# A change to a kernel

A Trainium2 kernel in Tile. Each change is traced through the code before it is run; then its result is given, and at the end why.

## The inputs

From the reference program:

~~~python
D_MODEL = 1024
BATCH = 1
SEQ = 512
DEPTH = 2
N_MIXERS = 3
N_MLA_LAYERS = (DEPTH + N_MIXERS - 1) // N_MIXERS
N_MLSTM_LAYERS = (DEPTH + N_MIXERS - 2) // N_MIXERS
N_RWKV_LAYERS = DEPTH // N_MIXERS
RMS_EPS = 1e-6
FFN_HIDDEN = 2816
MLA_HEADS = 8
MLA_Q_RANK = 512
MLA_KV_RANK = 256
MLA_NOPE = 128
MLA_ROPE = 64
MLA_V = 128
ROPE_THETA = 10000.0
Q_BLOCK = 128
MLSTM_HEADS = 8
MLSTM_QK = 64
MLSTM_V = 128
MLSTM_CONV = 4
MLSTM_CHUNK = 64
RWKV_HEAD = 64
RWKV_HEADS = D_MODEL // RWKV_HEAD
RWKV_DECAY_LORA = 64
RWKV_A_LORA = 64
RWKV_GATE_LORA = 128
RWKV_GN_EPS = 64e-5
kernel_name = 'hybrid_mla_mlstm_rwkv7_macaron'
F32 = jnp.float32
~~~

The reference program's inputs, by name, type and shape:

~~~text
x: float32 [1, 512, 1024]
positions: int32 [1, 512]
ffn_norm: float32 [2, 2, 1024]
ffn_w_gate: float32 [2, 2, 1024, 2816]
ffn_w_up: float32 [2, 2, 1024, 2816]
ffn_w_down: float32 [2, 2, 2816, 1024]
mix_norm: float32 [2, 1024]
final_norm: float32 [1024]
mla_w_a: float32 [1, 1024, 832]
mla_q_norm: float32 [1, 512]
mla_w_qb: float32 [1, 512, 1536]
mla_kv_norm: float32 [1, 256]
mla_w_kvb: float32 [1, 256, 2048]
mla_w_o: float32 [1, 1024, 1024]
ml_w_in: float32 [1, 1024, 3088]
ml_b_if: float32 [1, 16]
ml_conv_w: float32 [1, 4, 1024]
ml_conv_b: float32 [1, 1024]
ml_out_norm: float32 [1, 1024]
ml_w_o: float32 [1, 1024, 1024]
rw_mu: float32 [0, 6, 1024]
rw_w_r: float32 [0, 1024, 1024]
rw_w_k: float32 [0, 1024, 1024]
rw_w_v: float32 [0, 1024, 1024]
rw_w0: float32 [0, 1024]
rw_w1: float32 [0, 1024, 64]
rw_w2: float32 [0, 64, 1024]
rw_a0: float32 [0, 1024]
rw_a1: float32 [0, 1024, 64]
rw_a2: float32 [0, 64, 1024]
rw_g1: float32 [0, 1024, 128]
rw_g2: float32 [0, 128, 1024]
rw_k_k: float32 [0, 1024]
rw_k_a: float32 [0, 1024]
rw_r_k: float32 [0, 16, 64]
rw_ln_w: float32 [0, 1024]
rw_ln_b: float32 [0, 1024]
rw_w_o: float32 [0, 1024, 1024]
~~~

## The kernel

This version passes the check below. Parts that the changes do not touch are left out, as marked.

~~~python
from contextlib import ExitStack
import numpy as np
import concourse.bacc as bacc
import concourse.bass as bass
import concourse.tile as tile
from concourse import mybir
from concourse.bass_utils import run_bass_kernel_spmd
F32 = mybir.dt.float32
F32R = mybir.dt.float32r
BF16 = mybir.dt.bfloat16
I32 = mybir.dt.int32
AF = mybir.ActivationFunctionType
ALU = mybir.AluOpType
AX = mybir.AxisListType
P = 128
T = 512
D = 1024
ND = D // P
NT = T // P
NF = 22
H = 8
W = 1024
NU = NF // 2
NB = 2
ARENA = 28
LOADS = 2
AHEAD = 2
WARM = 36
EPS = 1e-6
V_FFN = 0
V_MIX = V_FFN + 4 * ND
V_FIN = V_MIX + 2 * ND
V_QN = V_FIN + ND
V_KVN = V_QN + 4
V_CONVW = V_KVN + 2
V_CONVB = V_CONVW + 4 * ND
V_BIF = V_CONVB + ND
V_ON = V_BIF + 1
V_END = V_ON + ND
class Trunk:
    def __init__(self, ctx, tc, t, out):
        self.tc, self.nc, self.t, self.out = tc, tc.nc, t, out
        self.const = ctx.enter_context(tc.tile_pool(name="const", bufs=1))
        self.wp = ctx.enter_context(tc.tile_pool(name="wp", bufs=3))
        self.tmp = ctx.enter_context(tc.tile_pool(name="tmp", bufs=8))
        self.small = ctx.enter_context(tc.tile_pool(name="small", bufs=2))
        self.ps = ctx.enter_context(tc.tile_pool(name="ps", bufs=6, space=bass.MemoryType.PSUM))
        self.ps2 = ctx.enter_context(tc.tile_pool(name="ps2", bufs=2, space=bass.MemoryType.PSUM))
        self.arena = ctx.enter_context(tc.tile_pool(name="arena", bufs=ARENA))
        self.x = [self.const.tile([P, T], F32, name=f"x{d}") for d in range(ND)]
        self.chunks, self.loads, self.loaded, self.split, self.made = [], [], [], [], {}
        self.first = 0
    def duo(self, name="pr", dt=F32R):
        return self.arena.tile([P, W], dt, name=name, tag="duo")
    def pair(self, name="pr"):
        d = self.duo(name)
        return d[:, :T], d[:, T:]
    def bank(self, name="mm"):
        return self.ps.tile([P, T], F32, name=name, tag="mm")
    def t512(self, name="t"):
        return self.tmp.tile([P, T], F32, name=name, tag="t")
    def load_later(self, name, step=W, pool=None, plus=None):
        self.loads.append((name, [(a, min(a + step, W)) for a in range(0, W, step)], pool, plus))
        return "load", len(self.loads) - 1
    def plan(self, name, n=W, src=None):
        if src is None:
            src = self.load_later(name)
            self.loads[-1] = name, [(0, n)], None, None
        self.chunks.append((name, n, src))
    def load_pieces(self):
        name, pieces, pool, plus = self.loads[len(self.loaded)]
        def row(name, *at):
            ap = self.t[name]
            for j in at:
                ap = ap[j]
            return ap
        ap = row(*name)
        raw = self.duo(pool, F32) if pool else self.wp.tile([P, W], F32, name="raw", tag="raw")
        self.loaded.append(raw)
        for a, b in pieces:
            self.nc.sync.dma_start(out=raw[:, a:b], in_=ap[:, a:b])
            yield
        if plus:
            self.nc.gpsimd.dma_start(out=raw, in_=row(*plus), accum_op=ALU.add)
    def load_to(self, n):
        while len(self.loaded) < min(n, len(self.loads)):
            list(self.load_pieces())
    def value(self, src):
        if src[0] == "load":
            self.first = max(self.first, src[1] + 1)
            self.load_to(self.first)
            return self.loaded[src[1]]
        if src[1] not in self.made:
            _, n, a, b, new = src
            a, b = self.value(a), self.value(b)
            t = self.duo("sum", F32) if new else b
            self.nc.vector.tensor_tensor(out=t, in0=a, in1=b, op=ALU.add)
            self.made[n] = t
        return self.made[src[1]]
    def split_pieces(self, pieces, ahead=True):
        _, n, src = self.chunks[len(self.split)]
        raw = self.value(src)
        hi = self.wp.tile([P, W], F32R, name="whi", tag="whi")
        lo = self.wp.tile([P, W], F32R, name="wlo", tag="wlo")
        self.split.append((hi, lo))
        for a, b in pieces or [(0, n)]:
            self.nc.scalar.copy(out=hi[:, a:b], in_=raw[:, a:b])
            self.nc.vector.tensor_tensor(out=lo[:, a:b], in0=raw[:, a:b], in1=hi[:, a:b].bitcast(F32),
                                         op=ALU.subtract)
            yield
        if ahead:
            self.load_to(self.first + LOADS)
    def split_next(self):
        if len(self.split) < len(self.chunks):
            list(self.split_pieces(None))
    def defer(self, n, step):
        self.later.append((self.used + n, step))
    def weights(self, *name):
        i = self.used
        assert self.chunks[i][0] == name, (self.chunks[i], name)
        self.used += 1
        for at in [x for x in self.later if x[0] <= self.used]:
            self.later.remove(at)
            at[1]()
        while len(self.split) <= min(i + AHEAD, len(self.chunks) - 1):
            self.split_next()
        hi, lo = self.split[i]
        return lambda c, n=P: (hi[:, c:c + n], lo[:, c:c + n])
    def mm3(self, out, lhs, rhs, start, stop):
        mm = self.nc.tensor.matmul
        mm(out, lhs[0], rhs[0], start=start, stop=False)
        mm(out, lhs[0], rhs[1], start=False, stop=False)
        mm(out, lhs[1], rhs[0], start=False, stop=stop)
    def mm3_(self, out, pairs, start, stop):
        for n, (a, b) in enumerate(pairs):
            self.nc.tensor.matmul(out, a, b, start=start and n == 0, stop=stop and n == len(pairs) - 1)
    def split_to(self, pr, src, scale=None):
        hi, lo = pr
        if scale is None:
            self.nc.scalar.copy(out=hi, in_=src)
            self.nc.vector.tensor_tensor(out=lo, in0=src, in1=hi.bitcast(F32), op=ALU.subtract)
        else:
            self.nc.scalar.activation(hi, src, AF.Identity, scale=scale)
            self.nc.vector.scalar_tensor_tensor(out=lo, in0=src, scalar=scale, in1=hi.bitcast(F32),
                                                op0=ALU.mult, op1=ALU.subtract)
    def project(self, w, bank):
        for k in range(ND):
            self.mm3(bank, w(k * P), self.xg[k], k == 0, k == ND - 1)
    def project2(self, w, bank):
        hi, lo = (a.rearrange("p (k m) -> p k m", k=ND)[:, :, 64:] for a in w(0, W))
        self.nc.scalar.copy(out=hi, in_=lo.bitcast(F32))
        for k in range(ND):
            for i in range(2):
                self.nc.tensor.matmul(bank, w(k * P)[0], self.xg[k][i], start=k + i == 0, stop=k + i == ND)
    def vec(self, c):
        return self.par[:, c:c + 1]
    def norm_begin(self, gcol):
        self.xg = [None] * ND
        self.gcol = gcol
        self.acc = self.small.tile([P, T], F32, name="acc", tag="acc", bufs=2)
        self.nacc = 0
    def norm_split(self, d):
        self.xg[d] = self.pair()
        self.split_to(self.xg[d], self.x[d], self.vec(self.gcol + d))
    def norm_square(self, d):
        self.square(self.acc, self.x[d], self.nacc == 0)
        self.nacc += 1
    def norm_tile(self, d):
        if self.gcol is not None:
            self.norm_split(d)
        self.norm_square(d)
    def square(self, acc, src, first):
        if first:
            self.nc.scalar.activation(acc, src, AF.Square)
        else:
            sq = self.t512("sq")
            self.nc.scalar.activation(sq, src, AF.Square)
            self.nc.vector.tensor_tensor(out=acc, in0=acc, in1=sq, op=ALU.add)
    def rstd(self, acc, n, times=None):
        st = self.ps2.tile([P, T], F32, name="st", tag="st")
        for q in range(NT):
            self.nc.tensor.matmul(st[:, q:q + 1], acc[:, q * P:(q + 1) * P], self.ones[:, 0:1], start=True, stop=True)
        ms = self.small.tile([P, NT], F32, name="ms", tag="ms")
# ... lines 184 to 188 left out
        r = self.small.tile([P, NT], F32, name="r", tag="r", bufs=6)
        self.nc.gpsimd.tensor_tensor(out=r, in0=ms, in1=self.mhalf[:, 0:NT], op=ALU.pow)
        return r
    def spread(self, r):
        hi = self.small.tile([P, NT], F32R, name="rh", tag="rh")
        lo = self.small.tile([P, NT], F32, name="rl", tag="rl")
        self.split_to((hi, lo), r)
        bc = self.ps2.tile([P, T], F32, name="bc", tag="st")
        for n, part in enumerate((hi.bitcast(F32), lo)):
            diag = self.tmp.tile([P, T], F32R, name="diag", tag="t")
# ... lines 199 to 204 left out
    def along(self, r, name="rb"):
        rb = self.small.tile([P, T], F32, name=name, tag="rb", bufs=2)
        self.nc.scalar.copy(out=rb, in_=self.spread(r))
        return rb
    def begin(self, gcol):
# ... lines 210 to 212 left out
        self.mhalf = self.const.tile([P, NT], F32, name="mhalf")
        nc.vector.memset(self.mhalf, -0.5)
        warm = self.small.tile([P, P], BF16, name="warm", tag="warm", bufs=1)
        nc.vector.memset(warm, 0.0)
        nc.scalar.copy(out=warm[:, 0:1], in_=warm[:, 1:2])
        idle = self.ps2.tile([P, T], F32, name="idle", tag="st")
        for i in range(WARM):
            nc.tensor.matmul(idle[:, 0:P], warm, warm, start=True, stop=True)
        self.par = self.const.tile([P, V_END], F32, name="par")
        nc.gpsimd.dma_start(out=self.par, in_=self.t["vecs"])
        cst = self.const.tile([P, self.t["cst"].shape[1]], F32, name="cst")
# ... lines 224 to 229 left out
        self.sign = cst[:, 4 * P + 1:4 * P + 2]
# ... lines 231 to 245 left out
    def constants(self):
        nc = self.nc
        self.onesr = self.const.tile([P, P], F32R, name="onesr")
        nc.scalar.copy(out=self.onesr, in_=self.ones)
        self.pick = self.const.tile([P, P + 40], F32R, name="pick")
        nc.gpsimd.memset(self.pick.bitcast(F32), 0.0)
        nc.gpsimd.memset(self.pick[:, 39:40].bitcast(F32), 1.0)
        self.selr = self.const.tile([P, 8], F32R, name="selr")
        nc.scalar.copy(out=self.selr, in_=self.sel)
        self.identb = self.const.tile([P, P], BF16, name="identb")
        nc.scalar.copy(out=self.identb, in_=self.ident)
        self.maskb = self.const.tile([P, P], BF16, name="maskb")
        nc.scalar.copy(out=self.maskb, in_=self.mask)
    def stats(self):
        while self.todo:
            self.norm_square(self.todo.pop(0))
        r = self.rstd(self.acc, D)
        return r, self.along(r)
    def normed_blocks(self, rb):
        nc = self.nc
        v = nc.vector
        ops = self.ops = {}
        def block(c, n):
            b = self.duo("xn", F32)
            for k in range(4):
                t = slice(n * 256, n * 256 + 256)
                v.scalar_tensor_tensor(out=b[:, k * 256:k * 256 + 256], in0=self.x[4 * c + k][:, t],
                                       scalar=self.vec(self.gcol_now + 4 * c + k), in1=rb[:, t],
                                       op0=ALU.mult, op1=ALU.mult)
            return b
        def split(p, b):
            ops[p] = self.duo(f"b{p}h"), self.duo(f"b{p}l")
            self.split_to(ops[p], b)
        b11 = block(0, 0)
        yield
        split(1, b11)
        yield
        b12 = block(0, 1)
        yield
        b22 = block(1, 1)
        yield
        t3 = self.duo("t3", F32)
        v.tensor_tensor(out=t3, in0=b22, in1=b12, op=ALU.subtract)
        v.tensor_tensor(out=b12, in0=b11, in1=b12, op=ALU.subtract)
        yield
        v.tensor_tensor(out=b11, in0=t3, in1=b11, op=ALU.add)
        split(6, b11)
        yield
        split(5, b12)
        yield
        split(7, t3)
        yield
        b21 = block(1, 0)
        yield
        split(2, b21)
        yield
        split(3, b22)
        yield
        v.tensor_tensor(out=b11, in0=b11, in1=b21, op=ALU.subtract)
        split(4, b11)
        yield
    def plain(self, f, j, half, xg, act):
        nc = self.nc
        g, u = self.bank("g"), self.bank("u")
        for k0 in range(0, ND, 4):
            w = self.weights("wgc", f, j, half, k0 // 4)
            for k in range(4):
                for b, o in ((g, 0), (u, P)):
                    self.mm3(b, w(k * 256 + o), xg[k0 + k], k0 + k == 0, k0 + k == ND - 1)
        if j + half == 0:
            if f == 0:
                self.constants()
            _, self.rb = self.stats()
            steps = self.normed_blocks(self.rb)
            for i in range(12):
                self.defer(1 + i // 2, lambda: next(steps))
        gr, ur = self.t512("gr"), self.t512("ur")
        nc.vector.tensor_tensor(out=gr, in0=g, in1=self.rb, op=ALU.mult)
        nc.vector.tensor_tensor(out=ur, in0=u, in1=self.rb, op=ALU.mult)
        nc.scalar.activation(gr, gr, AF.Silu)
        nc.vector.tensor_tensor(out=act, in0=gr, in1=ur, op=ALU.mult)
    def seven(self, act):
        nc = self.nc
        v = nc.vector
        HT = T // 2
        mm = nc.tensor.matmul
        def product(bank, p, first, last):
            w = self.weights("st", p)
            bh, bl = self.ops[p]
            for e in range(2):
                out = bank[:, e * HT:e * HT + HT]
                for k in range(4):
                    wh, wl = w(e * T + k * P)
                    b = slice(k * HT, k * HT + HT)
                    mm(out, wh, bh[:, b], start=first and e + k == 0, stop=False, skip_group_check=True)
                    mm(out, wh, bl[:, b], start=False, stop=False, skip_group_check=True)
                    mm(out, wl, bh[:, b], start=False, stop=last and e + k == 4, skip_group_check=True)
        def finish(c, dst):
            s = self.t512("sg")[:, :HT]
            nc.scalar.activation(s, c[:, :HT], AF.Silu)
            v.tensor_tensor(out=dst, in0=s, in1=c[:, HT:], op=ALU.mult)
        bx, by, bz, bw = (self.bank(n) for n in ("px", "py", "pz", "pw"))
        product(bx, 1, True, False)
        u2 = self.t512("u2")
        nc.scalar.copy(out=u2, in_=bx)
        product(by, 6, True, True)
        v.tensor_tensor(out=u2, in0=u2, in1=by, op=ALU.subtract)
        product(bz, 5, True, False)
        u4 = self.t512("u4")
        v.tensor_tensor(out=u4, in0=u2, in1=bz, op=ALU.add)
        product(bw, 7, True, False)
        v.scalar_tensor_tensor(out=u4, in0=bw, scalar=-1.0, in1=u4, op0=ALU.mult, op1=ALU.subtract)
        finish(u4, act[:, T + HT:])
        product(bx, 2, False, True)
        finish(bx, act[:, :HT])
        product(bz, 3, False, True)
        c12 = self.t512("c12")
        v.tensor_tensor(out=c12, in0=u2, in1=bz, op=ALU.add)
        finish(c12, act[:, HT:T])
        product(bw, 4, False, True)
        v.scalar_tensor_tensor(out=u2, in0=bw, scalar=-1.0, in1=u2, op0=ALU.mult, op1=ALU.subtract)
        finish(u2, act[:, T:T + HT])
    def ffn(self, f, next_gain):
        nc = self.nc
        xg = self.xg
        self.gcol_now = self.gcol
        acts, parts = [], []
        for j in range(NU):
            act = self.duo("act", F32)
            acts.append(act)
            if j < NB:
                for half in range(2):
                    self.plain(f, j, half, xg, act[:, half * T:half * T + T])
            else:
                self.seven(act)
        self.norm_begin(next_gain)
        def part(c):
            parts.append((self.duo("ah"), self.duo("al")))
            self.split_to(parts[c], acts[c])
        part(0)
        for h in range(2):
            banks = [self.bank(f"y{d}") for d in range(4)]
            ws = []
            if h and f == 0:
                steps = self.angles()
                for i in range(8):
                    self.defer(1 + i, lambda: next(steps))
            for c in range(NU):
                if h == 0 and c < NU - 1:
                    part(c + 1)
                ws.append(self.weights("wdn", f, h, c))
                a = [tuple(p[:, i * T:i * T + T] for p in parts[c]) for i in range(2)]
                if c < NU - 2:
                    for i in range(2):
                        for d in range(4):
                            self.mm3(banks[d], ws[-1](i * T + d * P), a[i], c + i == 0, False)
            for d in range(4):
                for i in range(4):
                    a = tuple(p[:, i % 2 * T:i % 2 * T + T] for p in parts[NU - 2 + i // 2])
                    self.mm3(banks[d], ws[-2 + i // 2](i % 2 * T + d * P), a, False, i == 3)
                x = self.x[4 * h + d]
                nc.vector.scalar_tensor_tensor(out=x, in0=banks[d], scalar=0.5, in1=x, op0=ALU.mult, op1=ALU.add)
                self.norm_tile(4 * h + d)
    def plan_ffn(self, f):
        for j in range(NB):
            for half in range(2):
                for k in range(2):
                    self.plan(("wgc", f, j, half, k))
        for j in range(NU - NB):
            a11, a21, a22, a12 = (("wgs", f, j, i) for i in range(4))
            s1 = self.load_later(a22, pool="sum", plus=a21)
            b11 = self.load_later(a11)
            s3 = self.load_later(a21, plus=a11)
            a11 = b11
            a12 = self.load_later(a12, pool="raw")
            a22 = self.load_later(a22)
            n = 2 * (f * NU + j)
            s2 = "sum", n, a11, s1, True
            s4 = "sum", n + 1, a12, s2, False
            for p, src in ((1, a11), (6, s2), (5, s1), (7, s3), (2, a12), (3, s4), (4, a22)):
                self.plan(("st", p), W, src)
        for h in range(2):
            for c in range(NU):
                self.plan(("wdn", f, h, c))
    def angles(self):
        nc = self.nc
        v = nc.vector
        pos = self.tmp.tile([P, T], I32, name="pos", tag="t")
        nc.gpsimd.dma_start(out=pos, in_=self.t["pos"].broadcast_to([P, T]))
        r = self.t512("r")
        v.tensor_scalar(r, pos, self.invf, None, ALU.mult)
        parts, rest = [], 2 * np.pi
        for _ in range(5):
            m, e = np.frexp(rest)
            c = float(np.ldexp(np.floor(np.ldexp(m, 12)), e - 12))
            parts.append(c)
            rest -= c
        big = 1.5 * 2.0 ** 23
        ns = []
        yield
        for bits in (20, 10, 0):
            n = self.t512("n")
            v.tensor_scalar(n, r, 0.5 / np.pi / 2.0 ** bits, big, ALU.mult, ALU.add)
            v.tensor_scalar(n, n, big, 2.0 ** bits, ALU.subtract, ALU.mult)
            for c in parts[:2]:
                v.scalar_tensor_tensor(out=r, in0=n, scalar=-c, in1=r, op0=ALU.mult, op1=ALU.add)
            ns.append(n)
            yield
        for c in parts[2:]:
            for n in ns:
                v.scalar_tensor_tensor(out=r, in0=n, scalar=-c, in1=r, op0=ALU.mult, op1=ALU.add)
            yield
        v.tensor_scalar(r, r, np.pi - 1e-6, -(np.pi - 1e-6), ALU.min, ALU.max)
        self.cos = self.small.tile([P, T], F32, name="cos", tag="hold", bufs=5)
        self.sin = self.small.tile([P, T], F32, name="sin", tag="hold", bufs=5)
        nc.scalar.activation(self.sin, r, AF.Sin, scale=self.sign)
        h = self.t512("h")
        nc.scalar.activation(h, r, AF.Sin, scale=0.5)
        v.tensor_tensor(out=h, in0=h, in1=h, op=ALU.mult)
        v.tensor_scalar(self.cos, h, -2.0, 1.0, ALU.mult, ALU.add)
        yield
    def rope(self, bank, cos, sin):
        nc = self.nc
        sw, t = self.t512("sw"), self.t512("t")
        for a in range(0, P, 32):
            b = a ^ 32
            nc.scalar.copy(out=sw[a:a + 32], in_=bank[b:b + 32])
        nc.vector.tensor_tensor(out=t, in0=bank, in1=cos, op=ALU.mult)
        nc.vector.tensor_tensor(out=sw, in0=sw, in1=sin, op=ALU.mult)
        nc.vector.tensor_tensor(out=t, in0=t, in1=sw, op=ALU.add)
        return t
    def halves(self, hi, lo, src):
        for (h, a), (l, _) in zip(hi, lo):
            self.nc.scalar.copy(out=h, in_=src[a])
            self.nc.vector.tensor_tensor(out=l, in0=src[a], in1=h.bitcast(F32), op=ALU.subtract)
    def scaled(self, pr, bank, by):
        t = self.t512("sc")
        self.nc.vector.tensor_tensor(out=t, in0=bank, in1=by, op=ALU.mult)
        self.split_to(pr, t)
    def mla(self, next_gain):
        nc = self.nc
        v = nc.vector
        xg = self.xg
        acc = [self.small.tile([P, T], F32, name=f"acc{i}", tag="acc", bufs=2) for i in range(2)]
        A, B = slice(0, 64), slice(64, P)
        def latent(i):
            b = self.bank("lat")
            self.project(self.weights("wa", i), b)
            return b
        def gained(b, a, col, first):
            f = self.t512("lat")
            nc.scalar.activation(f, b, AF.Identity, scale=self.vec(col))
            self.square(a, b, first)
            return f
        def normed(fs, by):
            prs = [self.pair() for _ in fs]
            for pr, f in zip(prs, fs):
                v.tensor_tensor(out=f, in0=f, in1=by, op=ALU.mult)
                self.split_to(pr, f)
            return prs
        def small(name):
            return self.small.tile([P, NT], F32, name=name, tag=name, bufs=1)
# ... lines 508 to 531 left out
        kns, qns, qrs, vs, outs = {}, {}, {}, {}, {}
        def project_k(p):
            chunk["kv"] = w = self.weights("wkv", p)
            for e in range(2):
                b = self.bank("kn")
                for k in range(2):
                    self.mm3(b, w(e * 256 + k * P), ckv[k], k == 0, k == 1)
                kns[2 * p + e] = self.pair()
                self.split_to(kns[2 * p + e], b)
# ... lines 541 to 553 left out
        def project_qn(p):
            w = self.weights("wqn", p)
            for e in range(2):
                b = self.bank("qn")
                for k in range(4):
                    self.mm3(b, w(e * T + k * P), cq[k], k == 0, k == 3)
                qns[2 * p + e] = self.pair()
                self.split_to(qns[2 * p + e], b)
        def project_qr(p):
            w = self.weights("wqr", p)
            b = self.bank("qr")
            for k in range(4):
                self.mm3(b, w(k * P), cq[k], k == 0, k == 3)
            qrs[p] = qr = self.pair()
            t = self.rope(b, self.cos, self.sin)
            self.halves([(qr[0][A], A), (qr[1][B], B)], [(qr[0][B], A), (qr[1][A], B)], t)
# ... lines 570 to 582 left out
        def scores(h):
# ... lines 584 to 586 left out
            for i in range(NT):
# ... lines 588 to 594 left out
                mx = self.small.tile([P, 3], F32, name="mx", tag="mx", bufs=6)
# ... lines 596 to 603 left out
        def turn(h):
            banks = [self.bank("pt"), self.bank("pt"), self.ps2.tile([P, T], F32, name="pt", tag="st")]
            for i in range(NT):
                for j in range(i + 1):
                    b, c = place[j]
                    c += (i - j) * P
                    nc.tensor.transpose(out=banks[b][:, c:c + P], in_=probs[h][i][:, j * P:(j + 1) * P],
                                        identity=self.ident)
            pts[h] = [self.pair() for _ in range(3)]
            for b, pr, n in zip(banks, pts[h], (512, 512, 256)):
                self.split_to((pr[0][:, :n], pr[1][:, :n]), b[:, :n])
        def mix(h):
            b = self.ps2.tile([P, T], F32, name="o", tag="st")
# ... lines 617 to 626 left out
            self.split_to(outs[h], b)
        def out(part, i):
            self.mix_out("wo", part, i, outs)
        fill = [[(project_v, 2)], [(project_qr, 2)], [(project_qn, 2)],
# ... lines 631 to 646 left out
    def plan_mla(self):
        for i in range(7):
            self.plan(("wa", i))
        def kv(p):
            self.plan(("wkv", p))
        def q(p):
            self.plan(("wqr", p), 512)
            self.plan(("wqn", p))
        kv(0), kv(1), kv(2), q(0), q(1), q(2), kv(3), q(3)
        for part in range(2):
            for i in range(4):
                self.plan(("wo", part, i))
    def mlstm(self, next_gain):
        nc = self.nc
        v, s = nc.vector, nc.scalar
        xg = self.xg
# ... lines 663 to 667 left out
        A, B = slice(0, 64), slice(64, P)
        def conv(i):
            b = self.bank("qk")
            self.project(self.weights("wqk", i), b)
            p, y = self.t512("p"), self.t512("conv")
            v.tensor_tensor(out=p, in0=b, in1=rb, op=ALU.mult)
            v.tensor_scalar(y, p, self.vec(V_CONVW + 3 * ND + i), self.vec(V_CONVB + i), ALU.mult, ALU.add)
            for j in range(1, 4):
                v.scalar_tensor_tensor(out=y[:, j:], in0=p[:, :T - j], scalar=self.vec(V_CONVW + (3 - j) * ND + i),
                                       in1=y[:, j:], op0=ALU.mult, op1=ALU.add)
            s.activation(y, y, AF.Silu)
            pr = self.pair()
            if i < 4:
                qz = self.pair("qz")
                for z, e, o in ((qz[0], A, B), (qz[1], B, A)):
                    nc.gpsimd.memset(z[o].bitcast(F32), 0.0)
                    s.copy(out=z[e], in_=y[e])
                s.copy(out=pr[0][B], in_=y[A])
                s.copy(out=pr[1][A], in_=y[B])
                v.tensor_tensor(out=pr[0][A], in0=y[A], in1=qz[0][A].bitcast(F32), op=ALU.subtract)
                v.tensor_tensor(out=pr[1][B], in0=y[B], in1=qz[1][B].bitcast(F32), op=ALU.subtract)
                pr = pr + qz
            else:
                self.halves([(pr[0][A], A), (pr[1][B], B)], [(pr[0][B], A), (pr[1][A], B)], y)
            qk[i] = pr
        vs = {}
        def values(half):
            banks = [self.bank("v") for _ in range(NT)]
            for c in range(4):
# ... lines 697 to 707 left out
        tiles = lambda a: a.rearrange("p (a b) -> p a b", a=NT)
        def turn(bank, c, src, row=0):
            n, m = src.shape
            nc.tensor.transpose(out=bank[0:m, c:c + n], in_=src, identity=self.ident[row:row + n, row:row + n])
        def small(name, n=32):
            return self.small.tile([P, n], F32, name=name, tag=name, bufs=1)
# ... lines 714 to 741 left out
        em = self.small.tile([P, T], F32, name="em", tag="rb", bufs=2)
# ... lines 743 to 764 left out
        ws, sums, nums, ys, sg, acc, which = {}, {}, {}, {}, {}, {}, {}
# ... lines 766 to 779 left out
        def spread(rows, h):
            b = self.ps2.tile([P, T], F32, name="spread", tag="st")
            nc.tensor.matmul(b, self.selr[:, h:h + 1].broadcast_to([P, P]), rows, start=True, stop=True)
            return b
        def decay(h):
            q, k = qk[h // 2], qk[4 + h // 2][h % 2]
            br = spread(rows, h)
            banks = [self.bank("s") for _ in range(3)]
            for i in range(NT):
                b, c = place[i]
                key = slice(i * P, (i + 1) * P)
                self.mm3_(banks[b][:, c:c + T - i * P],
                          [(k[:, key], q[2 + h % 2][:, i * P:]), (k[:, key], q[h % 2][:, i * P:])], True, True)
            dg = self.t512("dg")
            v.tensor_tensor(out=tiles(dg), in0=tiles(br), in1=self.maskT[:, None, :].broadcast_to([P, NT, P]),
                            op=ALU.add)
            dw = [self.t512("dw") for _ in range(3)]
            for i in range(NT):
                for j in range(i, NT):
                    b, c = place[i]
                    c += (j - i) * P
                    src = dg if i == j else br
                    w = which[i, j] + h
                    s.activation(dw[b][:, c:c + P], src[:, j * P:(j + 1) * P], AF.Exp, bias=cols[:, w:w + 1])
            ws[h] = []
            for b, n in zip(range(3), (512, 512, 256)):
                v.scalar_tensor_tensor(out=dw[b][:, :n], in0=banks[b][:, :n], scalar=0.125, in1=dw[b][:, :n],
                                       op0=ALU.mult, op1=ALU.mult)
                pr = self.pair()
                self.split_to((pr[0][:, :n], pr[1][:, :n]), dw[b][:, :n])
                ws[h].append(pr)
            for i in range(1, NT):
                b, c = place[i]
                n = T - i * P
                v.tensor_tensor(out=dw[0][:, i * P:], in0=dw[0][:, i * P:], in1=dw[b][:, c:c + n], op=ALU.add)
            sums[h] = self.pair()
            self.split_to(sums[h], dw[0])
        def gate(h):
            b = self.bank("og")
            self.project(self.weights("wog", h), b)
            sg[h] = self.small.tile([P, T], F32, name="sg", tag="hold", bufs=5)
            v.tensor_tensor(out=sg[h], in0=b, in1=rb, op=ALU.mult)
            s.activation(sg[h], sg[h], AF.Sigmoid)
            if h in nums:
                gain(h)
        def gain(h):
            v.scalar_tensor_tensor(out=sg[h], in0=sg[h], scalar=self.vec(V_ON + h), in1=nums.pop(h),
                                   op0=ALU.mult, op1=ALU.mult)
        def mix(h):
            num = self.bank("num")
            first, last = h % 4 == 0, h % 4 == 3
            if first:
                acc["rows"] = self.ps2.tile([P, T], F32, name="rows", tag="st")
# ... lines 833 to 848 left out
            def squares():
                self.mm3_(acc["rows"], [(row(32 + h), pr[0]), (row(32 + h), pr[1])], False, last)
            return squares
        def factors(half, squares):
            for f in squares:
                f()
# ... lines 855 to 860 left out
            v.scalar_tensor_tensor(out=a[g8], in0=sq[g8], scalar=1.0 / P, in1=n[g8],
                                   op0=ALU.mult, op1=ALU.add)
            yield
            ab = self.bank("ab")
            for j in range(NT):
                turn(ab, 8 * j, a[g8, j * P:(j + 1) * P])
            fc, fp = small("fc", 16), small("fp", 16)
            s.copy(out=tiles(fc), in_=tiles(ab[:, 0:32])[:, :, 4 * half:4 * half + 4])
            nc.gpsimd.tensor_tensor(out=fp, in0=fc, in1=self.mhalf[:, 0:1].broadcast_to([P, 16]), op=ALU.pow)
            yield
            fb = self.bank("fb")
            for j in range(NT):
                turn(fb, j * P, fp[:, 4 * j:4 * j + 4])
            self.split_to((frows[0:4], frows[32:36]), fb[0:4])
            yield
        def gated(h):
            v.tensor_tensor(out=sg[h], in0=spread(frows, h % 4), in1=sg[h], op=ALU.mult)
            ys[h] = self.pair()
            self.split_to(ys[h], sg[h])
        def out(part, i):
            self.mix_out("wo2", part, i, ys)
        def gates(p):
            gate(2 * p)
            gate(2 * p + 1)
        def decays(p):
            decay(2 * p)
            decay(2 * p + 1)
# ... lines 888 to 893 left out
        for p in range(3):
            a, b = 2 * p, 2 * p + 1
            conv(p + 5)
            gate(a + 2)
            pending = [mix(a), mix(b)]
            if p == 1:
                steps = factors(0, pending)
                for i in (1, 2, 4):
                    self.defer(i, lambda: next(steps))
                values(1)
                for i in range(4):
                    gated(i)
            if p != 2:
                gate(b + 2)
            if p != 1:
                for f in pending:
                    f()
            decay(a + 2)
            conv(p + 2) if p < 2 else out(0, 0)
            decay(b + 2)
        gate(7)
        pending = [mix(6), mix(7)]
        steps = factors(1, pending)
        for i in range(3):
            self.defer(1, lambda: next(steps))
            out(0, 1 + i)
        for i in range(4, 8):
            gated(i)
        self.norm_begin(next_gain)
        for i in range(4):
            out(1, i)
    def mix_out(self, name, part, i, src):
        w = self.weights(name, part, i)
        for j in range(2):
            b = self.bank("y")
            for k in range(4):
                self.mm3(b, w((j * 4 + k) * P), src[part * 4 + k], k == 0, k == 3)
            d = 2 * i + j
            self.nc.vector.tensor_tensor(out=self.x[d], in0=b, in1=self.x[d], op=ALU.add)
            if part:
                self.norm_tile(d)
    def plan_mlstm(self):
        self.plan(("wig",))
        def qk(i):
            self.plan(("wqk", i))
            self.plan(("wqk", 4 + i))
        def values(half):
            for c in range(4):
                self.plan(("wvm", half, c))
        def gates(*hs):
            for h in hs:
                self.plan(("wog", h))
        qk(0)
        values(0)
# ... lines 948 to 955 left out
        gates(6)
        self.plan(("wo2", 0, 0))
        gates(7)
        for i in range(1, 8):
            self.plan(("wo2", i // 4, i % 4))
    def finish(self):
        nc = self.nc
        rb = self.spread(self.rstd(self.acc, D))
        for d in range(ND):
            o = self.t512("o")
            nc.vector.scalar_tensor_tensor(out=o, in0=self.x[d], scalar=self.vec(V_FIN + d), in1=rb,
                                           op0=ALU.mult, op1=ALU.mult)
            nc.sync.dma_start(out=self.out[d * P:(d + 1) * P, :], in_=o)
    def run(self, phases):
        gains = {"f0": V_FFN, "f1": V_FFN + ND, "f2": V_FFN + 2 * ND, "f3": V_FFN + 3 * ND,
                 "a": V_MIX, "m": V_MIX + ND, "end": None}
        for p in phases:
            if p[0] == "f":
                self.plan_ffn(int(p[1]))
            elif p == "a":
                self.plan_mla()
            else:
                self.plan_mlstm()
        self.begin(gains[phases[0]])
        if phases[0] != "f0":
            self.constants()
            list(self.angles())
        for p, q in zip(phases, phases[1:] + ["end"]):
            if p[0] == "f":
                self.ffn(int(p[1]), gains[q])
            elif p == "a":
                self.mla(gains[q])
            else:
                self.mlstm(gains[q])
        self.finish()
INV_FREQ = [
    1, 0.749894202, 0.562341332, 0.421696514,
# ... lines 993 to 1000 left out
def layout(i):
    i = {k: np.asarray(v) for k, v in i.items()}
    c = np.ascontiguousarray
    a = {"xT": c(i["x"][0].T), "pos": c(i["positions"])}
    gu = np.stack([i["ffn_w_gate"].reshape(4, D, NF, P), i["ffn_w_up"].reshape(4, D, NF, P)])
    pairs = gu.reshape(2, 4, 2, 4, P, 2, NU, P)
    a["wgc"] = c(pairs[:, :, :, :, :, :, :NB].transpose(1, 6, 5, 2, 4, 3, 0, 7)).reshape(4, NB, 2, 2, P, W)
    blocks = pairs[..., NB:, :].transpose(1, 6, 5, 2, 4, 0, 3, 7)
    blocks = blocks.reshape(4, NU - NB, 4, P, W)
    a["wgs"] = c(blocks[:, :, [0, 2, 3, 1]])
    dn = i["ffn_w_down"].reshape(4, 2, NU, P, 2, T)
    a["wdn"] = c(dn.transpose(0, 4, 2, 3, 1, 5)).reshape(4, 2, NU, P, W)
    def tiles(w):
        ki, m = w.shape[0] // P, w.shape[1] // P
        return w.reshape(ki, P, m, P).transpose(2, 1, 0, 3).reshape(m, P, ki * P)
    wa = i["mla_w_a"][0]
    q, kv, pe = wa[:, :512], wa[:, 512:768], wa[:, 768:]
    a["wa"] = c(tiles(np.concatenate([kv, pe, pe, q], 1)))
    wkv = i["mla_w_kvb"][0].reshape(2, P, 4, 2, 2, P)
    a["wkv"] = c(np.concatenate([wkv[:, :, :, :, 0].transpose(2, 1, 3, 0, 4).reshape(4, P, 512),
                                 wkv[:, :, :, :, 1].transpose(2, 1, 0, 3, 4).reshape(4, P, 512)], 2))
    wq = i["mla_w_qb"][0].reshape(4, P, 4, 2, 192)
    a["wqn"] = c(wq[..., :P].transpose(2, 1, 3, 0, 4)).reshape(4, P, W)
    a["wqr"] = c(wq[..., P:].transpose(2, 1, 0, 3, 4)).reshape(4, P, 512)
    def wout(w):
        return c(w.reshape(2, 4, P, 4, 2, P).transpose(0, 3, 2, 4, 1, 5)).reshape(2, 4, P, W)
    a["wo"] = wout(i["mla_w_o"][0])
    a["wo2"] = wout(i["ml_w_o"][0])
# ... lines 1029 to 1033 left out
    a["wqk"] = c(tiles(wi[:, :1024]))
    a["wvm"] = c(wi[:, 1024:2048].reshape(4, 2, P, 2, T).transpose(3, 0, 2, 1, 4)).reshape(2, 4, P, W)
    a["wog"] = c(tiles(wi[:, 2048:3072]))
    def cols(v):
        return v.reshape(-1, P).T
    bif = np.zeros((P, 1), np.float32)
    bif[0:8, 0], bif[32:40, 0] = i["ml_b_if"][0, :8], i["ml_b_if"][0, 8:]
# ... lines 1041 to 1046 left out
    invf = np.tile(np.array(INV_FREQ, np.float32), 4)[:, None]
    sign = np.tile(np.repeat(np.array([-1, 1], np.float32), 32), 2)[:, None]
    sel = np.concatenate([np.eye(32, 8), np.eye(96, 8)]).astype(np.float32)
    a["cst"] = c(np.concatenate([ident, ones, later, later.T, invf, sign, sel], 1))
    return a
PHASES = ["f0", "a", "f1", "f2", "m", "f3"]
def build(arrays, phases=PHASES):
    nc = bacc.Bacc("TRN2", target_bir_lowering=False, num_devices=1)
    t = {n: nc.dram_tensor("in_" + n, v.shape, mybir.dt.from_np(v.dtype), kind="ExternalInput").ap()
         for n, v in arrays.items()}
    out = nc.dram_tensor("outT", (D, T), F32, kind="ExternalOutput").ap()
    with tile.TileContext(nc) as tc, ExitStack() as ctx:
        Trunk(ctx, tc, t, out).run(phases)
    return nc
def kernel(**inputs):
    arrays = layout(inputs)
    nc = build(arrays)
    r = run_bass_kernel_spmd(nc, [{"in_" + n: v for n, v in arrays.items()}], core_ids=[0])
    return np.ascontiguousarray(np.asarray(r.results[0]["outT"]).T).reshape(1, T, D)
~~~

## The check

Each version is built for the chip and then run in the instruction-level simulator with its race detector on. The run must end, and the outputs must be finite and agree with the reference within bounds. A version can fail by a data race, a semaphore race, a deadlock, NaN or inf, wrong values, a read of memory that it has not written, or a refusal by the build. The simulator fills memory that was never written with NaN and refuses most reads of bytes that still belong to an earlier tile. Tile gives a tile its slot at its first write; tiles of one tag take their slots in the order in which the code first writes them, while other ready work may be reordered; a deadlock over slots is found when the kernel is built.

## Change 1, to the kernel above

~~~diff
--- before.py
+++ after.py
@@ -22,8 +22,9 @@
 W = 1024
 NU = NF // 2
 NB = 2
+DC = 3
 ARENA = 28
-LOADS = 2
+LOADS = 4
 AHEAD = 2
 WARM = 36
 EPS = 1e-6
@@ -47,7 +48,8 @@
         self.ps = ctx.enter_context(tc.tile_pool(name="ps", bufs=6, space=bass.MemoryType.PSUM))
         self.ps2 = ctx.enter_context(tc.tile_pool(name="ps2", bufs=2, space=bass.MemoryType.PSUM))
         self.arena = ctx.enter_context(tc.tile_pool(name="arena", bufs=ARENA))
-        self.x = [self.const.tile([P, T], F32, name=f"x{d}") for d in range(ND)]
+        self.xx = [self.const.tile([P, 2, T], F32, name=f"xx{d}") for d in range(ND // 2)]
+        self.x = [self.xx[d // 2][:, d % 2] for d in range(ND)]
         self.chunks, self.loads, self.loaded, self.split, self.made = [], [], [], [], {}
         self.first = 0
     def duo(self, name="pr", dt=F32R):
@@ -67,23 +69,29 @@
             src = self.load_later(name)
             self.loads[-1] = name, [(0, n)], None, None
         self.chunks.append((name, n, src))
+    def row(self, name, *at):
+        ap = self.t[name]
+        for j in at:
+            ap = ap[j]
+        return ap
     def load_pieces(self):
         name, pieces, pool, plus = self.loads[len(self.loaded)]
-        def row(name, *at):
-            ap = self.t[name]
-            for j in at:
-                ap = ap[j]
-            return ap
-        ap = row(*name)
+        ap = self.row(*name)
         raw = self.duo(pool, F32) if pool else self.wp.tile([P, W], F32, name="raw", tag="raw")
         self.loaded.append(raw)
         for a, b in pieces:
             self.nc.sync.dma_start(out=raw[:, a:b], in_=ap[:, a:b])
             yield
         if plus:
-            self.nc.gpsimd.dma_start(out=raw, in_=row(*plus), accum_op=ALU.add)
+            self.nc.gpsimd.dma_start(out=raw, in_=self.row(*plus), accum_op=ALU.add)
     def load_to(self, n):
         while len(self.loaded) < min(n, len(self.loads)):
+            list(self.load_pieces())
+    def load_ahead(self):
+        while len(self.loaded) < min(self.first + LOADS, len(self.loads)):
+            if self.loads[len(self.loaded)][2] is None:
+                if sum(at[2] is None for at in self.loads[self.first:len(self.loaded)]) == 2:
+                    break
             list(self.load_pieces())
     def value(self, src):
         if src[0] == "load":
@@ -91,7 +99,7 @@
             self.load_to(self.first)
             return self.loaded[src[1]]
         if src[1] not in self.made:
-            _, n, a, b, new = src
+            _, n, a, b, new = src[:5]
             a, b = self.value(a), self.value(b)
             t = self.duo("sum", F32) if new else b
             self.nc.vector.tensor_tensor(out=t, in0=a, in1=b, op=ALU.add)
@@ -108,8 +116,10 @@
             self.nc.vector.tensor_tensor(out=lo[:, a:b], in0=raw[:, a:b], in1=hi[:, a:b].bitcast(F32),
                                          op=ALU.subtract)
             yield
+        if src[0] == "sum" and len(src) == 6:
+            self.nc.gpsimd.dma_start(out=raw, in_=self.row(*src[5]), accum_op=ALU.add)
         if ahead:
-            self.load_to(self.first + LOADS)
+            self.load_ahead()
     def split_next(self):
         if len(self.split) < len(self.chunks):
             list(self.split_pieces(None))
@@ -304,7 +314,7 @@
         v.tensor_tensor(out=b11, in0=b11, in1=b21, op=ALU.subtract)
         split(4, b11)
         yield
-    def plain(self, f, j, half, xg, act):
+    def plain(self, f, j, half, xg, outs):
         nc = self.nc
         g, u = self.bank("g"), self.bank("u")
         for k0 in range(0, ND, 4):
@@ -323,8 +333,8 @@
         nc.vector.tensor_tensor(out=gr, in0=g, in1=self.rb, op=ALU.mult)
         nc.vector.tensor_tensor(out=ur, in0=u, in1=self.rb, op=ALU.mult)
         nc.scalar.activation(gr, gr, AF.Silu)
-        nc.vector.tensor_tensor(out=act, in0=gr, in1=ur, op=ALU.mult)
-    def seven(self, act):
+        nc.vector.tensor_tensor(out=outs, in0=gr, in1=ur, op=ALU.mult)
+    def seven(self, outs):
         nc = self.nc
         v = nc.vector
         HT = T // 2
@@ -355,57 +365,160 @@
         v.tensor_tensor(out=u4, in0=u2, in1=bz, op=ALU.add)
         product(bw, 7, True, False)
         v.scalar_tensor_tensor(out=u4, in0=bw, scalar=-1.0, in1=u4, op0=ALU.mult, op1=ALU.subtract)
-        finish(u4, act[:, T + HT:])
+        finish(u4, outs[3])
         product(bx, 2, False, True)
-        finish(bx, act[:, :HT])
+        finish(bx, outs[0])
         product(bz, 3, False, True)
         c12 = self.t512("c12")
         v.tensor_tensor(out=c12, in0=u2, in1=bz, op=ALU.add)
-        finish(c12, act[:, HT:T])
+        finish(c12, outs[1])
         product(bw, 4, False, True)
         v.scalar_tensor_tensor(out=u2, in0=bw, scalar=-1.0, in1=u2, op0=ALU.mult, op1=ALU.subtract)
-        finish(u2, act[:, T:T + HT])
+        finish(u2, outs[2])
     def ffn(self, f, next_gain):
-        nc = self.nc
+        v = self.nc.vector
         xg = self.xg
         self.gcol_now = self.gcol
-        acts, parts = [], []
+        acts, slabs = [], []
         for j in range(NU):
-            act = self.duo("act", F32)
-            acts.append(act)
+            g, i = divmod(j - DC, 4)
+            if j < DC:
+                acts.append(self.duo("act", F32))
+                outs = [acts[j][:, i * 256:i * 256 + 256] for i in range(4)]
+            else:
+                if i == 0:
+                    slabs.append([self.duo("slab", F32) for _ in range(4)])
+                outs = [a[:, i * 256:i * 256 + 256] for a in slabs[g]]
             if j < NB:
                 for half in range(2):
-                    self.plain(f, j, half, xg, act[:, half * T:half * T + T])
+                    self.plain(f, j, half, xg, acts[j][:, half * T:half * T + T])
             else:
-                self.seven(act)
+                self.seven(outs)
+            if i == 3 and j > DC:
+                b11, b12, _, b22 = slabs[g]
+                v.tensor_tensor(out=b12, in0=b22, in1=b12, op=ALU.subtract)
+                v.tensor_tensor(out=b12, in0=b12, in1=b11, op=ALU.add)
         self.norm_begin(next_gain)
-        def part(c):
+        self.down_plain(f, acts, self.operands(slabs))
+        self.down_seven(slabs)
+    def down_plain(self, f, acts, steps):
+        parts = []
+        for act in acts:
             parts.append((self.duo("ah"), self.duo("al")))
-            self.split_to(parts[c], acts[c])
-        part(0)
+            self.split_to(parts[-1], act)
+        for i in range(20):
+            self.defer(1 + i if i < 6 else 2 * i - 3, lambda: next(steps, None))
+        if f == 0:
+            angles = self.angles()
+            for i in range(8):
+                self.defer(2 + 2 * i, lambda: next(angles))
         for h in range(2):
             banks = [self.bank(f"y{d}") for d in range(4)]
             ws = []
-            if h and f == 0:
-                steps = self.angles()
-                for i in range(8):
-                    self.defer(1 + i, lambda: next(steps))
-            for c in range(NU):
-                if h == 0 and c < NU - 1:
-                    part(c + 1)
+            for c in range(DC):
                 ws.append(self.weights("wdn", f, h, c))
                 a = [tuple(p[:, i * T:i * T + T] for p in parts[c]) for i in range(2)]
-                if c < NU - 2:
+                if c < DC - 1:
                     for i in range(2):
                         for d in range(4):
                             self.mm3(banks[d], ws[-1](i * T + d * P), a[i], c + i == 0, False)
             for d in range(4):
-                for i in range(4):
-                    a = tuple(p[:, i % 2 * T:i % 2 * T + T] for p in parts[NU - 2 + i // 2])
-                    self.mm3(banks[d], ws[-2 + i // 2](i % 2 * T + d * P), a, False, i == 3)
+                for i in range(2):
+                    self.mm3(banks[d], ws[-1](i * T + d * P), a[i], False, i == 1)
                 x = self.x[4 * h + d]
-                nc.vector.scalar_tensor_tensor(out=x, in0=banks[d], scalar=0.5, in1=x, op0=ALU.mult, op1=ALU.add)
-                self.norm_tile(4 * h + d)
+                v = self.nc.vector
+                v.scalar_tensor_tensor(out=x, in0=banks[d], scalar=0.5, in1=x, op0=ALU.mult, op1=ALU.add)
+    def operands(self, slabs):
+        v = self.nc.vector
+        self.ops = {}
+        def split(p, g, b):
+            self.ops[p, g] = self.duo(f"b{p}h"), self.duo(f"b{p}l")
+            self.split_to(self.ops[p, g], b)
+        def less(g, b):
+            v.tensor_tensor(out=b, in0=slabs[g][1], in1=b, op=ALU.subtract)
+        for g in range(2):
+            b11, t2, b21, b22 = slabs[g]
+            split(1, g, b11)
+            yield
+            split(6, g, t2)
+            yield
+            split(3, g, b22)
+            less(g, b22)
+            yield
+            split(5, g, b22)
+            yield
+        for g in range(2):
+            b11, t2, b21, b22 = slabs[g]
+            less(g, b11)
+            split(7, g, b11)
+            yield
+            split(2, g, b21)
+            yield
+        for g in range(2):
+            less(g, slabs[g][2])
+            split(4, g, slabs[g][2])
+            yield
+    def down_seven(self, slabs):
+        nc = self.nc
+        v = nc.vector
+        HT = T // 2
+        mm = nc.tensor.matmul
+        def product(banks, p, c, first=True, last=True):
+            w = self.weights("dn", p)
+            bh, bl = self.ops[p, c // 2]
+            for j in range(2):
+                k = (c % 2 * 2 + j) * HT
+                bh_, bl_ = bh[:, k:k + HT], bl[:, k:k + HT]
+                begin, end = first and c + j == 0, last and c == 3 and j == 1
+                for m in range(4):
+                    out = banks[m // 2][:, m % 2 * HT:m % 2 * HT + HT]
+                    wh, wl = w(j * T + m * P)
+                    mm(out, wh, bh_, start=begin and m % 2 == 0, stop=False, skip_group_check=True)
+                    mm(out, wh, bl_, start=False, stop=False, skip_group_check=True)
+                    mm(out, wl, bh_, start=False, stop=end and m % 2 == 1, skip_group_check=True)
+        two = lambda a: a.rearrange("p (a b) -> p a b", a=2)
+        def add(half, n, src, sign):
+            for b in range(2):
+                x = self.xx[2 * half + b][:, :, n * HT:n * HT + HT]
+                v.scalar_tensor_tensor(out=x, in0=two(src[b]), scalar=sign, in1=x, op0=ALU.mult, op1=ALU.add)
+        def banks(name):
+            return [self.bank(name) for _ in range(2)]
+        bx, by, bz = banks("dx"), banks("dy"), banks("dz")
+        bv = [self.ps2.tile([P, T], F32, name="dv", tag="st") for _ in range(2)]
+        for c in range(5):
+            if c < 4:
+                product(bx, 1, c)
+                product(by, 6, c)
+                product(bz, 5, c)
+            if c:
+                product(bv, 3, c - 1)
+        xs = [self.t512("xs") for _ in range(2)]
+        for b in range(2):
+            nc.scalar.activation(xs[b], bx[b], AF.Identity, scale=0.5)
+        u2 = [self.t512("u2") for _ in range(2)]
+        for b in range(2):
+            v.scalar_tensor_tensor(out=u2[b], in0=by[b], scalar=-0.5, in1=xs[b], op0=ALU.mult, op1=ALU.add)
+        u4 = [self.t512("u4") for _ in range(2)]
+        for b in range(2):
+            v.scalar_tensor_tensor(out=u4[b], in0=bz[b], scalar=0.5, in1=u2[b], op0=ALU.mult, op1=ALU.add)
+        add(0, 1, bv, 0.5)
+        add(0, 1, u4, 1.0)
+        add(0, 0, xs, 1.0)
+        add(1, 1, u4, -1.0)
+        add(1, 0, u2, -1.0)
+        bw, bx = banks("dw"), banks("dx")
+        for c in range(4):
+            product(bw, 7, c, last=False)
+            product(bx, 2, c)
+        add(1, 1, bw, -0.5)
+        add(0, 0, bx, 0.5)
+        for d in range(4):
+            self.norm_tile(d)
+        for c in range(4):
+            product(bw, 4, c, first=False)
+        add(1, 0, bw, -0.5)
+        for d in range(4, 8):
+            self.norm_tile(d)
     def plan_ffn(self, f):
         for j in range(NB):
             for half in range(2):
@@ -425,8 +538,25 @@
             for p, src in ((1, a11), (6, s2), (5, s1), (7, s3), (2, a12), (3, s4), (4, a22)):
                 self.plan(("st", p), W, src)
         for h in range(2):
-            for c in range(NU):
+            for c in range(DC):
                 self.plan(("wdn", f, h, c))
+        sums = []
+        for c in range(5):
+            if c < 4:
+                a11, a21, a22, a12 = (("wds", f, i, c) for i in range(4))
+                s1 = self.load_later(a22, pool="sum", plus=a21)
+                a11 = self.load_later(a11)
+                sums.append(("sum", ("dn", f, c), a11, s1, True, a12))
+                for p, src in ((1, a11), (6, sums[c]), (5, s1)):
+                    self.plan(("dn", p), W, src)
+            if c:
+                self.plan(("dn", 3), W, ("sum", ("dn", f, c - 1)))
+        for c in range(4):
+            a11, a21, a22, a12 = (("wds", f, i, c) for i in range(4))
+            self.plan(("dn", 7), W, self.load_later(a21, pool="sum", plus=a11))
+            self.plan(("dn", 2), W, self.load_later(a12))
+        for c in range(4):
+            self.plan(("dn", 4), W, self.load_later(("wds", f, 2, c)))
     def angles(self):
         nc = self.nc
         v = nc.vector
@@ -905,10 +1035,13 @@
                     gated(i)
             if p != 2:
                 gate(b + 2)
-            if p != 1:
+            if p == 0:
                 for f in pending:
                     f()
             decay(a + 2)
+            if p == 2:
+                for f in pending:
+                    f()
             conv(p + 2) if p < 2 else out(0, 0)
             decay(b + 2)
         gate(7)
@@ -1009,7 +1142,9 @@
     blocks = blocks.reshape(4, NU - NB, 4, P, W)
     a["wgs"] = c(blocks[:, :, [0, 2, 3, 1]])
     dn = i["ffn_w_down"].reshape(4, 2, NU, P, 2, T)
-    a["wdn"] = c(dn.transpose(0, 4, 2, 3, 1, 5)).reshape(4, 2, NU, P, W)
+    a["wdn"] = c(dn[:, :, :DC].transpose(0, 4, 2, 3, 1, 5)).reshape(4, 2, DC, P, W)
+    blocks = dn[:, :, DC:].reshape(4, 2, 4, 2, P, 2, T).transpose(0, 5, 1, 2, 4, 3, 6).reshape(4, 4, 4, P, W)
+    a["wds"] = c(blocks[:, [0, 2, 3, 1]])
     def tiles(w):
         ki, m = w.shape[0] // P, w.shape[1] // P
         return w.reshape(ki, P, m, P).transpose(2, 1, 0, 3).reshape(m, P, ki * P)
~~~

### Trace

1. The diff, in order.
- Constants: `DC = 3` is new and `LOADS` goes from 2 to 4. `ARENA` stays 28.
- `self.xx`: four [P, 2, T] tiles replace eight [P, T] tiles, and `self.x[d]` becomes a view.
- `row` becomes a method. `load_ahead` replaces `load_to(self.first + LOADS)`. It touches tag "raw" in `wp` (3 slots) and tag "duo" (28 slots).
- `value` takes `src[:5]`. `split_pieces` adds an accumulating DMA into a sum.
- `plain` and `seven` write into `outs`. `ffn` makes three acts and two groups of four slabs, all tag "duo".
- `down_plain`, `operands` and `down_seven` replace the down projection (PSUM tags "mm" and "st").
- `plan_ffn` adds ("dn", p) chunks. In mlstm, the `pending` calls move. `layout` makes `wdn` shorter and adds `wds`.

2. The x tiles. Eight tiles of 2 KiB per partition become four of 4 KiB, so there is no growth. `two(src[b])` is [P, 2, 256] and `self.xx[2*half+b][:, :, n*HT:n*HT+HT]` is [P, 2, 256], covering d = 4*half+2b and the one after. In `product`, output m goes to `banks[m // 2]`, half m % 2, which is the same d. The shapes and indices agree.

3. Layout. `dn[:, :, DC:]` has 8 chunks and is reshaped to (f, i, c, jj, P, h, T), then transposed to (f, h, i, c, P, jj, T). The block index is 2h+i: 0 a11, 1 a12, 2 a21, 3 a22. `[0, 2, 3, 1]` gives a11, a21, a22, a12, as `plan_ffn` unpacks them. Offset `j * T + m * P` picks chunk jj and output m.

4. Algebra. After each group, b12 = B22 - B12 + B11 = T2. Product 5 uses T2 - B22 = B11 - B12, 7 uses T2 - B11 = B22 - B12, and 4 uses T2 - B21. With weights a11, a11+a21+a22, a21+a22, a11+a21, a12, s2+a12 and a22:
- Top left is P1 + P2.
- u2 = (P1 - by)/2, and u4 = u2 + bz/2.
- Top right is u4 + bv/2.
- Bottom right is -(u4 + P7/2).
- Bottom left is -(u2 + (P7+P4)/2).
Expanding bottom right: a11B11 - (a11+a21+a22)(B22-B12+B11) + (a21+a22)(B11-B12) + (a11+a21)(B22-B12) = -a21B12 - a22B22. Negated, this is C22. The algebra holds.

5. PSUM flags. In a bank, the only start is at c+j = 0, m even. The odd half then meets cleared bits and overwrites, as the Trainium skill's PSUM page describes for one `first_mm` shared by disjoint columns. Product 7 ends with `last=False` and 4 continues with `first=False`. The read of bw between them is a synchronised read in mid-group, which that page allows. Six "mm" banks plus two "st" banks are held, within 6 and 2.

6. `divmod(j - DC, 4)`: j = 2 gives g = -1, i = 3, but `j > DC` is false. j = 6 gives (0, 3) and j = 10 gives (1, 3). Slabs are made at j = 3 and j = 7. Outs index 3 is second half, second tokens, the same as the old `act[:, T + HT:]`.

7. Question: does `load_ahead` overrun the three "raw" slots? It stops when two unpooled loads already lie past `first`, so at most two wait besides the one in use. That closes for "raw". A pooled load has no such stop, so the arena needs a count.

8. Loads of one j in `plan_ffn` (gate/up): 0 s1 (duo), 1 a11 (raw), 2 s3 (raw), 3 a12 (`pool="raw"`, also a duo), 4 a22 (raw). The next j has 5 s1', 6 a11', 7 s3', 8 a12', 9 a22', then 10 s1''. Chunks run 1, 6, 5, 7, 2, 3, 4. By hand:
- Chunk 1: `first` = 2, limit 6. Loads up to and including 5 are issued, so s1' is taken.
- Chunks 6 and 5: s2 takes a duo. s1 is last read in the split of 5.
- Chunk 7: `first` = 3, limit 7. Load 6 goes (one unpooled ahead).
- Chunk 2: `first` = 4. Load 7 meets two unpooled (4 and 6) and breaks.
- Chunk 3: s4 is made in place in s2; a12 and then s2 become free.
- Chunk 4: `first` = 5, limit 9. Loads 7 and 8 go, so a12' is taken.
- Next chunk 1: `first` = 7, limit 11. Load 9 sees one unpooled (7) and goes; load 10, s1'', is pooled and goes.
- Next chunk 6: `t = self.duo("sum", F32)` for s2'.
At that write s1', a12' and s1'' are held and s2' is wanted: four weight duos. With `LOADS = 2` the limit at that chunk 1 was 9, so s1'' was not yet loaded and the figure was three.

9. The other duos in the loop. `normed_blocks` makes seven pairs `b{p}h`, `b{p}l`, which is 14, each read in every `seven` through j = 10. Its xn blocks and t3 are finished within six chunks, and xg is done after j = 1. Acts 0, 1, 2 hold 3 until `down_plain`. Slabs of group 0 hold 4 until `operands`.
Group 1's four are first written during j = 7: outs[3] after product 7, then outs[0], outs[1], outs[2]. From the end of j = 7 the total is 14 + 3 + 4 + 4 = 25. Before the change, at that point, acts 0 to 7 gave 14 + 8 = 22, and one act was added per j.

10. Case j = 8, chunk 6. With `AHEAD = 2` it is split at product 4 of j = 7, before outs[2] is written. 24 + 4 = 28, which fits. The outs[2] slab then needs a slot, and the split of chunk 5 for j = 8 can run earlier and free s1, since it needs only s1 and a whi/wlo slot released by earlier matmuls. No cycle there.

11. Case j = 9, chunk 6. It is split at `weights("st", 4)` of j = 8, when all 25 are written. Held: 25 + s1(9) + a12(9) + s1(10) = 28, and s2(9) is the 29th. Could any of the 28 be freed first?
- s1(9) is read by s2(9) itself, so it outlives that write.
- a12(9) is read by s4(9), which also reads s2(9).
- s1(10) is read by s2(10), which comes later in tag order.
- The 14 operands are read by products of j = 10, whose chunks are all split after chunk 6 of j = 9, which needs s2(9).
- Acts are read by splits that write later "ah"/"al" duos; slabs by `operands`, likewise later duos.
Reordering does not help, because first writes of one tag keep code order: s1(10) comes in `load_ahead` after chunk 1 of j = 9, before s2(9). The write of s2(9) waits for a slot that only its own successors can release. This is a cycle at f = 0 already.

12. Check of step 11 against the passing code: at j = 10, chunk 6, 14 + acts 0 to 8 and at most act 9 = 24, plus s1, a12, s2 = 27. Below 28, so the count agrees with a kernel that builds.

13. Remaining places. The added accumulate into a "sum" tile follows the copies that read it and precedes chunk 3's read; it is issued from GpSimd, which the DMA page requires for accumulation, and Tile orders it. The moved `pending` calls rest on partly omitted `mix` and `factors` lines; nothing is claimed there.

14. Weighing. Algebra, layout, PSUM groups and the "raw" ring hold. The arena needs 29 live duos with 28 slots at the s2 of j = 9 in the first FFN, and every possible release lies behind that write. The forecast is a slot deadlock found when the kernel is built, before any value is computed.

Verdict before the run: it deadlocks (chance of passing: 6 in 100).

### Result

The version deadlocked.

~~~text
DeadlockException: Deadlock detected!
Tile sum_2213 (needed by I-2214, InstTensorTensor from kernel.py::105) is waiting for a slot of tag 'duo' of pool 'arena' (bufs=28); all of that tag's slots are held by act_189, act_407, act_584, b1h_324, b1l_325, b2h_502, b2l_503, b3h_539, b3l_540, b4h_544, b4l_545, b5h_448, b5l_449, b6h_414, b6l_415, b7h_452, b7l_453, raw_2146, slab_1771, slab_1772, slab_1773, slab_1774, slab_821, slab_822, slab_823, slab_824, sum_1945, sum_2181.
Tile raw_2285 (needed by I-2286, InstDMACopy from kernel.py::83) is waiting for a slot of tag 'raw' (without tag= or offset=, a tile's tag is its name) of pool 'wp' (bufs=3); all of that tag's slots are held by raw_2049, raw_2143, raw_2179.
If the tiles on a line above must be live at the same time, raise bufs= for their tag or give some of them another tag.
  line 1198, in kernel: nc = build(arrays)
  line 1193, in build: with tile.TileContext(nc) as tc, ExitStack() as ctx:
~~~

## Trying a fix

Step 11 found this. sum_2213 is its 29th duo, s2(9). The 28 holders are three acts, fourteen operands, eight slabs, raw_2146 (a12(9)), sum_1945 (s1(9)) and sum_2181 (s1(10)). `LOADS = 4` fetches sum_2181 before sum_2213; a repair can delay it.

~~~diff
--- before.py
+++ after.py
@@ -25,5 +25,5 @@
 DC = 3
 ARENA = 28
-LOADS = 4
+LOADS = 3
 AHEAD = 2
 WARM = 36
~~~

With limit 10 at the next chunk 1, load 10 waits until chunk 7, after the split of chunk 5 ends s1. The gate and up loop then peaks at 25 + 3 = 28, with no spare slot. In code order the down projection stays below that: about 26 at its third weight chunk of seven products. "raw" keeps its bound of three. The moved `pending` calls rest partly on left-out lines and remain the main risk, with the values. Chance of passing: 85 in 100.

The patched version passed the check.

The patched version passed, so the run bears out that the gate and up loop fits 28 slots; it was not run on a chip. It did not measure the down projection's estimate of 26 or test the moved `pending` calls alone. The patch cures the fault. It gives up one step of the lookahead, part of the change, and leaves no spare slot by this count.

## Why change 1 failed

First writes of one tag keep code order, and a slot comes back only after its tile's last use; the rule comes from the stated slot order. So a tile fetched ahead of s2 must fit beside everything that s2's successors release. `load_ahead` breaks only when the next load is unpooled, so a pooled load that is next in line is bounded by `self.first + LOADS` alone. Before the change, the limit of 2 and acts that grew by one per j protected these lines.

On a chip. The build stops while the instructions are being ordered, so no program exists and nothing reaches a chip.

The trace in hindsight. The forecast before the change was right, with the right cause. Steps 8, 9 and 11 decided it, and the message bears out their count.

Step 4 is false where it says "Top left is P1 + P2": that omits the factor 0.5 that the code applies to both products and that the step writes for the other three blocks. Its expansion of bottom right is correct apart from that common factor.

Step 12 holds: 14 operands and acts 0 to 9 make 24, s1, a12 and s2 make 27, and the original kernel, which passes, is consistent with that.

The pass of the patched version settles, for the check, the doubts left on layout, algebra, PSUM groups and the moved `pending` calls, which step 13 left to omitted lines. It tests them together, not each alone.

To carry over. When a prefetch depth grows, or long-lived tiles are added to the tag it fetches into, count the live tiles of that tag at each first write, including prefetched tiles that stand ahead of the one being written; a stop that is tested only at unpooled loads does not hold back a pooled load that is next in line.
